# A change to a kernel

A Trainium2 kernel in Tile for eight cores. Each change is traced through the code before it is run; then its result is given, and at the end why.

## The inputs

From the reference program:

~~~python
D_MODEL = 2048
BATCH = 1
SEQ = 256
DEPTH = 2
HEAD_DIM = 128
A_WIDTH = D_MODEL // 2
A_GROUPS = A_WIDTH // 128
CHUNK = 128
B_HEADS = (D_MODEL // 2) // HEAD_DIM
B_WIDTH = B_HEADS * HEAD_DIM
DILATED_PAIRS = ((128, 1), (512, 4), (2048, 16))
ATT_BLOCK = 128
C_HEADS = D_MODEL // HEAD_DIM
C_WIDTH = C_HEADS * HEAD_DIM
D_FF = 4 * D_MODEL
N_EVEN = (DEPTH + 1) // 2
N_ODD = DEPTH // 2
RMS_EPS = 1e-6
LN_EPS = 1e-5
kernel_name = "hybrid_gmlp_dilated_stickbreak_trunk"
_drawn_inputs = setup_float32
def setup_float32(seed: int = 0) -> dict:
    key = jax.random.key(0)
    ks = jax.random.split(key, 16)
    f32 = jnp.float32
    def nrm(k, shape, scale):
        return jax.random.normal(k, shape, f32) * scale
    def gain(k, shape):
        return 1.0 + 0.02 * jax.random.normal(k, shape, f32)
    return {
        "x": jax.random.normal(ks[0], (BATCH, SEQ, D_MODEL), f32),
        "norm_pre_mix": gain(ks[1], (DEPTH, D_MODEL)),
        "norm_post_mix": gain(ks[2], (DEPTH, D_MODEL)),
        "norm_pre_ffn": gain(ks[3], (DEPTH, D_MODEL)),
        "norm_post_ffn": gain(ks[4], (DEPTH, D_MODEL)),
        "ab_w_in": nrm(ks[5], (N_EVEN, D_MODEL, 2 * A_WIDTH + 3 * B_WIDTH), D_MODEL ** -0.5),
        "sgu_ln_g": gain(ks[6], (N_EVEN, A_WIDTH)),
        "sgu_ln_b": nrm(ks[7], (N_EVEN, A_WIDTH), 0.02),
        "sgu_w": nrm(ks[8], (N_EVEN, A_GROUPS, CHUNK, CHUNK), CHUNK ** -0.5),
        "sgu_b": 1.0 + nrm(ks[9], (N_EVEN, A_GROUPS, CHUNK), 0.1),
        "ab_w_out": nrm(ks[10], (N_EVEN, A_WIDTH + B_WIDTH, D_MODEL), (A_WIDTH + B_WIDTH) ** -0.5),
        "sb_w_in": nrm(ks[11], (N_ODD, D_MODEL, 3 * C_WIDTH), D_MODEL ** -0.5),
        "sb_w_out": nrm(ks[12], (N_ODD, C_WIDTH, D_MODEL), C_WIDTH ** -0.5),
        "ffn_w1": nrm(ks[13], (DEPTH, D_MODEL, D_FF), D_MODEL ** -0.5),
        "ffn_w2": nrm(ks[14], (DEPTH, D_FF, D_MODEL), D_FF ** -0.5),
    }
def setup_float32(seed=0):
    import zlib
    import numpy as np
    out = dict(_drawn_inputs(seed))
    spreads = {}
    factors = {'norm_post_mix': 2.941,
     'norm_pre_ffn': 3.245,
     'norm_post_ffn': 10.363,
     'sgu_ln_g': 6.931,
     'sgu_ln_b': 7.124}
    for name, (base, spread) in spreads.items():
        noise = np.random.default_rng([zlib.crc32(name.encode()), seed]).standard_normal(out[name].shape)
        drawn = base * np.exp(spread * noise) if base else spread * noise
        out[name] = __import__('jax').numpy.asarray(drawn.astype(out[name].dtype))
    for name, factor in factors.items():
        out[name] = (out[name] * factor).astype(out[name].dtype)
    return out
def setup_inputs():
    return {k: jnp.asarray(v).astype(jnp.bfloat16) for k, v in setup_float32(0).items()}
~~~

## The kernel

This version passes the check below.

~~~python
import numpy as np
import concourse.bass as bass
import concourse.tile as tile
from concourse import mybir
F32 = mybir.dt.float32
BF16 = mybir.dt.bfloat16
ALU = mybir.AluOpType
ACT = mybir.ActivationFunctionType
AX = mybir.AxisListType
G8 = [list(range(8))]
NEG = -1.0e30
SC = 128.0 ** -0.5
EIGHT = ("core_a", "core_b", "hbm")
def input_shard_spec():
    return {
        "ffn_w1": (None, None, EIGHT),
        "ffn_w2": (None, EIGHT, None),
        "sb_w_out": (None, EIGHT, None),
    }
def _constants():
    p = np.arange(128)
    zsel = np.zeros((128, 240), np.float32)
    zsel[p, 112 + p % 16] = 1.0
    gmean = (p[:, None] % 16 == p[None, :] % 16).astype(np.float32) / 2048.0
    ident = np.eye(128, dtype=np.float32)
    d = p[:, None] + 128 - np.arange(256)[None, :]
    cnt = ((d >= 0) & (d <= 128)).astype(np.int64) + ((d >= 0) & (d % 4 == 0)) + ((d >= 0) & (d % 16 == 0))
    lnc = np.where(cnt > 0, np.log(np.maximum(cnt, 1)), NEG).astype(np.float32)
    dist = np.maximum(d, 0).astype(np.float32)
    negu = np.where(p[:, None] >= p[None, :], -1.0, 0.0).astype(np.float32)
    negone = -np.ones((128, 128), np.float32)
    mneg = np.where(p[:, None] >= p[None, :], NEG, 0.0).astype(np.float32)
    tril_t = (p[:, None] <= p[None, :]).astype(np.float32)
    selln = np.zeros((128, 4), np.float32)
    selln[np.arange(32), np.arange(32) % 4] = 1.0 / 1024.0
    slopes = np.exp2(-(np.arange(8, dtype=np.float32) + 1.0)).astype(np.float32)
    return {
        "gm": gmean,
        "id": ident,
        "l0": np.concatenate([ident, selln, lnc, dist], axis=1),
        "b0": np.concatenate([tril_t, zsel, mneg], axis=1),
        "l1": np.concatenate([negu, negone], axis=1),
        "slp": slopes.reshape(8, 1),
    }
def kernel(tc, ins, outs):
    nc = tc.nc
    out = outs[0]
    cst = {n: nc.inline_tensor(np.ascontiguousarray(v), f"c_{n}") for n, v in _constants().items()}
    from contextlib import ExitStack
    es = ExitStack()
    with es:
        P = es.enter_context(tc.sbuf_pool(name="persist", bufs=1))
        W = es.enter_context(tc.sbuf_pool(name="work", bufs=2))
        PA = es.enter_context(tc.psum_pool(name="pacc", bufs=3))
        PT = es.enter_context(tc.psum_pool(name="patt", bufs=2))
        PY = es.enter_context(tc.psum_pool(name="pys", bufs=1))
        PP = es.enter_context(tc.psum_pool(name="ptp", bufs=1))
        PS = es.enter_context(tc.psum_pool(name="psm", bufs=1))
        pid = nc.sync.partition_id()
        dep_info = mybir.DependencyInfo(mybir.DependencyClass.Sync, mybir.DependencyReason.DATA)
        chain = []
        def wdma(o, i, depth=4):
            d = nc.sync.dma_start(out=o, in_=i)
            if len(chain) >= depth:
                tc.add_manual_dep(d.ins, chain[-depth].ins.name, dep_info, reason="throttle")
            chain.append(d)
        xb = [P.tile([128, 256], BF16, name=f"xb{h}") for h in range(2)]
        x32 = [P.tile([128, 256], F32, name=f"x32{h}") for h in range(2)]
        gmt = P.tile([128, 128], F32, name="gmt")
        idt = P.tile([128, 128], BF16, name="idt")
        cl0 = P.tile([128, 644], F32, name="cl0")
        cb0 = P.tile([128, 496], BF16, name="cb0")
        cl1 = P.tile([128, 256], F32, name="cl1")
        slp = P.tile([128, 1], F32, name="slp")
        gm, idb = gmt[:], idt[:]
        idf, selln, lnc, dist = cl0[:, 0:128], cl0[0:32, 128:132], cl0[:, 132:388], cl0[:, 388:644]
        trilt, zsel, mneg = cb0[:, 0:128], cb0[:, 128:368], cb0[:, 368:496]
        negu, negone = cl1[:, 0:128], cl1[:, 128:256]
        gains = {}
        for nm in ("norm_pre_mix", "norm_post_mix", "norm_pre_ffn", "norm_post_ffn"):
            for l in range(2):
                gains[nm, l] = P.tile([128, 256], BF16, name=f"g_{nm}{l}")
        hrecv = [[P.tile([128, 128, 16], BF16, name=f"hr{h}{k}") for k in range(2)] for h in range(2)]
        yrecv = [[P.tile([128, 2048], BF16, name=f"yr{h}{k}") for k in range(2)] for h in range(2)]
        frecv = [P.tile([128, 8, 256], BF16, name=f"fr{h}") for h in range(2)]
        rst = P.tile([32, 128], F32, name="rst")
        lng = P.tile([128, 128], BF16, name="lng")
        lnb = P.tile([128, 128], BF16, name="lnb")
        bs = P.tile([1, 128], BF16, name="bs")
        wsg = P.tile([128, 128], BF16, name="wsg")
        epsr = P.tile([128, 1], F32, name="epsr")
        ones1 = P.tile([1, 128], BF16, name="ones1")
        cc = es.enter_context(tc.collective(
            replica_groups=G8,
            shared_outs=[t[:] for h in range(2) for k in range(2) for t in (hrecv[h][k], yrecv[h][k])]
            + [frecv[0][:], frecv[1][:], rst[:]],
            sems=19))
        sems = list(cc.sems)
        E = mybir.EngineType
        es.enter_context(tc.manual_schedule(engines={E.PE, E.Activation, E.DVE, E.SP}))
        x = ins["x"]
        for h in range(2):
            nc.sync.dma_start(out=xb[h][:],
                              in_=x[0][bass.ds(pid * 16 + 128 * h, 16), :].rearrange("t (j c) -> j t c", j=8))
        def load_gain(eng, nm, l):
            v = ins[nm][l].rearrange("(j c) -> j c", j=8).unsqueeze(1).to_broadcast([8, 16, 256])
            eng.dma_start(out=gains[nm, l][:], in_=v)
        nc.scalar.dma_start(out=gmt[:], in_=cst["gm"][:, :])
        load_gain(nc.scalar, "norm_pre_mix", 0)
        nc.gpsimd.dma_start(out=idt[:], in_=cst["id"][:, :])
        wv0 = ins["ab_w_in"][0].rearrange("(kt p) (s n) -> p kt s n", p=128, s=5)
        win = {}
        wo_src0 = ins["ab_w_out"][0].rearrange("(s q) n -> q s n", s=2)
        wslot = [P.tile([128, 2, 16, 128], BF16, name=f"mix0_{i}", tag=f"mix{i}") for i in range(3)]
        def load_win(nm, s):
            t = wslot[len(win) // 2][:, len(win) % 2]
            for q in range(2):
                wdma(t[:, 8 * q:8 * q + 8, :], wv0[:, 8 * q:8 * q + 8, s, bass.ds(pid * 128, 128)])
            win[nm] = t
        load_win("va", 1)
        load_win("u", 0)
        nc.sync.dma_start(out=cl0[:], in_=cst["l0"][:, :])
        load_win("q", 2)
        nc.sync.dma_start(out=slp[:], in_=cst["slp"][bass.ds(pid, 1), :].to_broadcast([128, 1]))
        nc.sync.dma_start(out=wsg[:], in_=ins["sgu_w"][0][bass.ds(pid, 1)].rearrange("o i j -> (o i) j"))
        nc.gpsimd.dma_start(out=cb0[:], in_=cst["b0"][:, :])
        load_win("k", 3)
        nc.sync.dma_start(out=lng[:], in_=ins["sgu_ln_g"][0:1, bass.ds(pid * 128, 128)].to_broadcast([128, 128]))
        nc.sync.dma_start(out=lnb[:], in_=ins["sgu_ln_b"][0:1, bass.ds(pid * 128, 128)].to_broadcast([128, 128]))
        nc.sync.dma_start(out=bs[:], in_=ins["sgu_b"][0][bass.ds(pid, 1), :])
        load_win("vb", 4)
        wo0 = []
        for n in range(4):
            t = P.tile([128, 2, 512], BF16, name=f"wo{n}", tag=f"wo{n}")
            wdma(t[:], wo_src0[bass.ds(pid * 128, 128), :, 512 * n:512 * n + 512])
            wo0.append(t)
        load_gain(nc.sync, "norm_post_mix", 0)
        load_gain(nc.sync, "norm_pre_ffn", 0)
        def load_ffn(l):
            w1, w2 = [], []
            s1 = ins["ffn_w1"][l].rearrange("(kt p) n -> p kt n", p=128)
            s2 = ins["ffn_w2"][l].rearrange("(kt p) n -> p kt n", p=128)
            for c in range(4):
                t = P.tile([128, 16, 256], BF16, name=f"w1_{l}{c}", tag=f"w1_{c}")
                for q in range(2):
                    wdma(t[:, 8 * q:8 * q + 8, :], s1[:, 8 * q:8 * q + 8, 256 * c:256 * c + 256])
                w1.append(t)
            for c in range(4):
                t = P.tile([128, 8, 512], BF16, name=f"w2_{l}{c}", tag=f"w2_{c}")
                for q in range(2):
                    wdma(t[:, 4 * q:4 * q + 4, :], s2[:, 4 * q:4 * q + 4, 512 * c:512 * c + 512])
                w2.append(t)
            return w1, w2
        def rstd(ss, n):
            ps = PS.tile([128, n], F32, name="ps")
            nc.tensor.matmul(ps[:], lhsT=gm, rhs=ss[:], start=True, stop=True)
            r = W.tile([128, n], F32, name="rr")
            nc.scalar.activation(r[:], ps[:], ACT.Ln, bias=epsr[:])
            nc.scalar.activation(r[:], r[:], ACT.Exp, scale=-0.5)
            return r
        def sumsq(src, ss):
            junk = W.tile([128, 256], F32, name="junk")
            nc.scalar.activation(junk[:], src, ACT.Square, accum_out=ss)
        def scale_h(h, r, gain):
            hb = W.tile([128, 256], BF16, name="hb")
            nc.vector.scalar_tensor_tensor(hb[:], x32[h][:], r, gain[:], ALU.mult, ALU.mult)
            return hb
        def send_h(hb, dst):
            tp = PP.tile([128, 256], BF16, name="tp")
            for c in range(2):
                nc.tensor.transpose(tp[:, 128 * c:128 * c + 128], hb[:, 128 * c:128 * c + 128], idb)
            snd = W.tile([128, 256], BF16, name="snd")
            nc.vector.tensor_copy(snd[:].rearrange("p (t j a) -> p a j t", a=2, j=8),
                                  tp[:].rearrange("p (a j t) -> p a j t", a=2, j=8))
            sem = sems.pop(0)
            cc.remote_dma_broadcast_einops(
                dst[:].rearrange("p (r t) k -> p r (t k)", r=8), snd[:], remote_sem=sem, repeat="R p c -> S p R c")
            cc.wait_inc(sem, 16, acquire=[dst[:]])
        class Norm:
            def __init__(self, h, recv, gpost, gpre=None, dst=None):
                self.h, self.recv, self.gpost, self.gpre, self.dst = h, recv, gpost, gpre, dst
            def s1(self):
                self.ys = PY.tile([128, 256], F32, name="ys")
                for j in range(8):
                    nc.tensor.matmul(self.ys[:], lhsT=zsel[:, 112 - 16 * j:240 - 16 * j],
                                     rhs=self.recv[:, 256 * j:256 * j + 256], start=(j == 0), stop=(j == 7))
                self.ss = W.tile([128, 1], F32, name="ss")
                sumsq(self.ys[:], self.ss[:])
            def s2(self):
                r = rstd(self.ss, 1)
                t = W.tile([128, 256], F32, name="yt")
                nc.vector.scalar_tensor_tensor(t[:], self.ys[:], r[:], self.gpost[:], ALU.mult, ALU.mult)
                if self.gpre is None:
                    self.fin(t)
                    return
                nc.vector.tensor_tensor(x32[self.h][:], x32[self.h][:], t[:], ALU.add)
                self.ss = W.tile([128, 1], F32, name="ss")
                sumsq(x32[self.h][:], self.ss[:])
            def s3(self):
                r = rstd(self.ss, 1)
                self.hb = scale_h(self.h, r[:], self.gpre)
            def s4(self):
                send_h(self.hb, self.dst)
            def fin(self, t):
                h = self.h
                xo = W.tile([128, 256], BF16, name="xo")
                nc.vector.tensor_tensor(xo[:], x32[h][:], t[:], ALU.add)
                sem = sems.pop(0)
                cc.remote_dma_broadcast_einops(frecv[h][:], xo[:], remote_sem=sem, repeat="R p c -> S p R c")
                cc.wait_inc(sem, 16, acquire=[frecv[h][:]])
                for j in range(8):
                    dst = out[0][128 * h:128 * h + 128, 256 * j:256 * j + 256].rearrange("(r t) c -> t r c", r=8)
                    eng = nc.sync if j % 2 == 0 else nc.scalar
                    eng.dma_start(out=dst, in_=frecv[h][16 * j:16 * j + 16])
        def row_parallel(h, lhs, wchunks, k, hooks={}):
            part = W.tile([128, 2048], BF16, name=f"part{h}", bufs=1)
            nk = len(lhs)
            for n in range(4):
                ps = PA.tile([128, 512], F32, name="acc")
                for i in range(nk):
                    nc.tensor.matmul(ps[:], lhsT=lhs[i], rhs=wchunks[n][:, i, :], start=(i == 0), stop=(i == nk - 1))
                if n % 2 == 0:
                    nc.scalar.copy(part[:, 512 * n:512 * n + 512], ps[:])
                else:
                    nc.vector.tensor_copy(part[:, 512 * n:512 * n + 512], ps[:])
                hooks.get(8 + n, lambda: None)()
            sem = sems.pop(0)
            cc.remote_dma_broadcast_einops(yrecv[h][k][:], part[:], remote_sem=sem, rearrange="R (S t) c -> S (R t) c")
            cc.wait_inc(sem, 16, acquire=[yrecv[h][k][:]])
            return yrecv[h][k]
        def ffn_half(h, hsrc, w1, w2, k, hooks):
            hid = W.tile([128, 8, 128], BF16, name=f"hid{h}", bufs=1)
            for c in range(4):
                ps = PA.tile([128, 512], F32, name="acc")
                for f in range(2):
                    for kt in range(16):
                        nc.tensor.matmul(ps[:, 128 * f:128 * f + 128], lhsT=w1[c][:, kt, 128 * f:128 * f + 128],
                                         rhs=hsrc[:, :, kt], start=(kt == 0), stop=(kt == 15))
                    if f == 1:
                        rl = W.tile([128, 256], F32, name="rl")
                        nc.scalar.activation(rl[:], ps[:, 0:256], ACT.Relu)
                        nc.vector.tensor_tensor(hid[:, 2 * c:2 * c + 2, :].rearrange("p a b -> p (a b)"),
                                                rl[:], rl[:], ALU.mult)
                    hooks.get(2 * c + f, lambda: None)()
            return row_parallel(h, [hid[:, i, :] for i in range(8)], w2, k, hooks)
        nc.vector.memset(epsr[:], 1e-6)
        nc.vector.memset(ones1[:], 1.0)
        nc.scalar.preload_act_table_set("natural_log_exp_and_others")
        ss0 = W.tile([128, 2], F32, name="ss0")
        for h in range(2):
            sumsq(xb[h][:], ss0[:, h:h + 1])
            nc.vector.tensor_copy(x32[h][:], xb[h][:])
        r0 = rstd(ss0, 2)
        hs = [hrecv[0][0], hrecv[1][0]]
        hb0 = [scale_h(h, r0[:, h:h + 1], gains["norm_pre_mix", 0]) for h in range(2)]
        for h in range(2):
            send_h(hb0[h], hs[h])
        def tok_block(w):
            ps = PA.tile([128, 512], F32, name="acc")
            for h in range(2):
                for kt in range(16):
                    nc.tensor.matmul(ps[:, 128 * h:128 * h + 128], lhsT=hs[h][:, :, kt], rhs=w[:, kt, :],
                                     start=(kt == 0), stop=(kt == 15))
            return ps
        def col_block(w):
            ps = PA.tile([128, 512], F32, name="acc")
            for h in range(2):
                for kt in range(16):
                    nc.tensor.matmul(ps[:, 128 * h:128 * h + 128], lhsT=w[:, kt, :], rhs=hs[h][:, :, kt],
                                     start=(kt == 0), stop=(kt == 15))
            return ps
        ps = tok_block(win["va"])
        vg = P.tile([128, 2, 128], F32, name="vg")
        st = P.tile([128, 4], F32, name="st")
        for h in range(2):
            nc.scalar.activation(vg[:, h, :], ps[:, 128 * h:128 * h + 128], ACT.Gelu, accum_out=st[:, 2 * h:2 * h + 1])
            jk = W.tile([128, 128], F32, name="jk")
            nc.scalar.activation(jk[:], vg[:, h, :], ACT.Square, accum_out=st[:, 2 * h + 1:2 * h + 2])
        psu = col_block(win["u"])
        pst = PS.tile([4, 128], F32, name="ps")
        nc.tensor.matmul(pst[:], lhsT=st[:], rhs=idf, start=True, stop=True)
        stT = P.tile([4, 128], F32, name="stT")
        nc.vector.tensor_copy(stT[:], pst[:])
        sem = sems.pop(0)
        cc.remote_dma_broadcast_einops(rst[:], stT[:], remote_sem=sem, repeat="R p c -> S (R p) c")
        cc.wait_inc(sem, 16, acquire=[rst[:]])
        ug = P.tile([128, 256], F32, name="ug")
        nc.scalar.activation(ug[:], psu[:, 0:256], ACT.Gelu)
        nc.scalar.preload_act_table_set("natural_log_exp_and_others")
        bias = P.tile([128, 256], F32, name="bias")
        nslp = P.tile([128, 1], F32, name="nslp")
        ps = col_block(win["q"])
        qT = P.tile([128, 256], BF16, name="qT")
        nc.vector.tensor_copy(qT[:], ps[:, 0:256])
        nc.vector.tensor_scalar_mul(nslp[:], slp[:], -1.0)
        nc.vector.scalar_tensor_tensor(bias[:], dist, nslp[:], lnc, ALU.mult, ALU.add)
        wt = P.tile([128, 128], BF16, name="wt")
        ps = col_block(win["k"])
        kT = P.tile([128, 256], BF16, name="kT")
        nc.vector.tensor_copy(kT[:], ps[:, 0:256])
        tpw = PP.tile([128, 256], BF16, name="tp")
        nc.tensor.transpose(tpw[:, 0:128], wsg[:], idb)
        pbs = []
        sps = []
        for h in range(2):
            nk = 128 * (h + 1)
            sp = PT.tile([128, 512], F32, name="att")
            nc.tensor.matmul(sp[:, 0:nk], lhsT=qT[:, 128 * h:128 * h + 128], rhs=kT[:, 0:nk], start=True, stop=True)
            sps.append(sp)
        for h in range(2):
            nk = 128 * (h + 1)
            sp = sps[h]
            s = W.tile([128, 256], F32, name="s")
            nc.vector.scalar_tensor_tensor(s[:, 0:nk], sp[:, 0:nk], SC, bias[:, 256 - nk:256], ALU.mult, ALU.add)
            nm = W.tile([128, 1], F32, name="nm")
            nc.vector.tensor_reduce(nm[:], s[:, 0:nk], AX.X, ALU.max, negate=True)
            den = W.tile([128, 1], F32, name="den")
            e = W.tile([128, 256], F32, name="e")
            nc.scalar.activation(e[:, 0:nk], s[:, 0:nk], ACT.Exp, bias=nm[:], accum_out=den[:])
            pbs.append((den, e, nk))
        nc.vector.tensor_tensor(wt[:], tpw[:, 0:128], trilt, ALU.mult)
        psl = PS.tile([128, 4], F32, name="ps")
        nc.tensor.matmul(psl[:], lhsT=rst[:], rhs=selln, start=True, stop=True)
        lst = P.tile([128, 2, 2], F32, name="lst")
        nc.vector.tensor_copy(lst[:].rearrange("p a b -> p (a b)"), psl[:])
        var = P.tile([128, 2], F32, name="var")
        nc.vector.tensor_tensor(var[:], lst[:, :, 0], lst[:, :, 0], ALU.mult)
        nc.vector.tensor_tensor(var[:], lst[:, :, 1], var[:], ALU.subtract)
        nc.vector.tensor_scalar(var[:], var[:], 0.0, 1e-5, ALU.max, ALU.add)
        nc.scalar.activation(var[:], var[:], ACT.Ln)
        nc.scalar.activation(var[:], var[:], ACT.Exp, scale=-0.5)
        for i in range(2):
            den, e, nk = pbs[i]
            rd = W.tile([128, 1], F32, name="rd")
            nc.vector.reciprocal(rd[:], den[:])
            pb = W.tile([128, 256], BF16, name="pb")
            nc.vector.tensor_scalar_mul(pb[:, 0:nk], e[:, 0:nk], rd[:])
            pbs[i] = pb
        vn = P.tile([128, 2, 128], F32, name="vn")
        vb16 = P.tile([128, 2, 128], BF16, name="vb16")
        for h in range(2):
            nc.vector.tensor_scalar(vn[:, h, :], vg[:, h, :], lst[:, h, 0:1], var[:, h:h + 1], ALU.subtract, ALU.mult)
            nc.vector.tensor_tensor(vn[:, h, :], vn[:, h, :], lng[:], ALU.mult)
            nc.vector.tensor_tensor(vb16[:, h, :], vn[:, h, :], lnb[:], ALU.add)
        psv = tok_block(win["vb"])
        vv = P.tile([128, 256], BF16, name="vv")
        nc.scalar.copy(vv[:], psv[:, 0:256])
        pT = []
        for h in range(2):
            nk = 128 * (h + 1)
            tp = PP.tile([128, 256], BF16, name="tp")
            for b in range(h + 1):
                nc.tensor.transpose(tp[:, 128 * b:128 * b + 128], pbs[h][:, 128 * b:128 * b + 128], idb)
            pt = P.tile([128, 256], BF16, name=f"pt{h}")
            nc.vector.tensor_copy(pt[:, 0:nk], tp[:, 0:nk])
            pT.append(pt)
        mix = PA.tile([128, 512], F32, name="acc")
        aT = P.tile([128, 256], BF16, name="aT")
        for h in range(2):
            o = mix[:, 128 * h:128 * h + 128]
            nc.tensor.matmul(o, lhsT=vb16[:, h, :], rhs=wt[:], start=True, stop=False)
            nc.tensor.matmul(o, lhsT=ones1[:], rhs=bs[:], start=False, stop=True)
        nc.vector.tensor_tensor(aT[:], mix[:, 0:256], ug[:], ALU.mult)
        oT = P.tile([128, 256], BF16, name="oT")
        for h in range(2):
            po = PT.tile([128, 512], F32, name="att")
            for b in range(h + 1):
                nc.tensor.matmul(po[:, 0:128], lhsT=vv[:, 128 * b:128 * b + 128], rhs=pT[h][:, 128 * b:128 * b + 128],
                                 start=(b == 0), stop=(b == h))
            nc.scalar.copy(oT[:, 128 * h:128 * h + 128], po[:, 0:128])
        yr = [row_parallel(h, [aT[:, 128 * h:128 * h + 128], oT[:, 128 * h:128 * h + 128]], wo0, 0) for h in range(2)]
        ffn0 = load_ffn(0)
        sbw = ins["sb_w_in"][0].rearrange("(kt p) (s n) -> p kt s n", p=128, s=3)
        qkv = []
        for s in range(3):
            t = P.tile([128, 16, 256], BF16, name=f"qkv{s}", tag=f"mix{s}")
            for q in range(2):
                wdma(t[:, 8 * q:8 * q + 8, :], sbw[:, 8 * q:8 * q + 8, s, bass.ds(pid * 256, 256)])
            qkv.append(t)
        for nm, l in (("norm_post_ffn", 0), ("norm_pre_mix", 1), ("norm_post_mix", 1), ("norm_pre_ffn", 1),
                      ("norm_post_ffn", 1)):
            load_gain(nc.sync, nm, l)
        nc.sync.dma_start(out=cl1[:], in_=cst["l1"][:, :])
        def mid(h, y, l, kind, k):
            if kind == "mix":
                return Norm(h, y, gains["norm_post_mix", l], gains["norm_pre_ffn", l], hrecv[h][k])
            return Norm(h, y, gains["norm_post_ffn", l], gains["norm_pre_mix", l + 1], hrecv[h][k])
        nA = mid(0, yr[0], 0, "mix", 1)
        nB = mid(1, yr[1], 0, "mix", 1)
        for s in (nA.s1, nA.s2, nA.s3, nA.s4, nB.s1, nB.s2, nB.s3, nB.s4):
            s()
        yA = ffn_half(0, nA.dst, *ffn0, 1, {})
        wo1 = []
        sbo = ins["sb_w_out"][0].rearrange("(s p) n -> p s n", p=128)
        for n in range(4):
            t = P.tile([128, 2, 512], BF16, name=f"wo1{n}", tag=f"wo{n}")
            wdma(t[:], sbo[:, :, 512 * n:512 * n + 512])
            wo1.append(t)
        nA = mid(0, yA, 0, "ffn", 0)
        yB = ffn_half(1, nB.dst, *ffn0, 1, {2: nA.s1, 3: nA.s2, 5: nA.s3, 6: nA.s4})
        ffn1 = load_ffn(1)
        nB = mid(1, yB, 0, "ffn", 0)
        q1, k1, v1 = {}, {}, {}
        def qk_half(h, s, hd, ps):
            for kt in range(16):
                nc.tensor.matmul(ps[:, 128 * hd:128 * hd + 128], lhsT=qkv[s][:, kt, 128 * hd:128 * hd + 128],
                                 rhs=hrecv[h][0][:, :, kt], start=(kt == 0), stop=(kt == 15))
        def q_half(h):
            ps = PA.tile([128, 512], F32, name="acc")
            for hd in range(2):
                qk_half(h, 0, hd, ps)
            q1[h] = P.tile([128, 256], BF16, name=f"q1{h}")
            nc.vector.tensor_scalar_mul(q1[h][:], ps[:, 0:256], SC)
        def k_half(h):
            ps = PA.tile([128, 512], F32, name="acc")
            for hd in range(2):
                qk_half(h, 1, hd, ps)
            k1[h] = P.tile([128, 256], BF16, name=f"k1{h}")
            nc.vector.tensor_copy(k1[h][:], ps[:, 0:256])
        def v_half(h):
            ps = PA.tile([128, 512], F32, name="acc")
            for kt in range(16):
                nc.tensor.matmul(ps[:, 0:256], lhsT=hrecv[h][0][:, :, kt], rhs=qkv[2][:, kt, :],
                                 start=(kt == 0), stop=(kt == 15))
            v1[h] = P.tile([128, 256], BF16, name=f"v1{h}")
            nc.vector.tensor_copy(v1[h][:], ps[:, 0:256])
        class Stick:
            def __init__(self, h):
                self.h, self.n = h, 256 * (h + 1)
            def z_(self):
                h, n = self.h, self.n
                z = self.z = PT.tile([128, 512], F32, name="att")
                for b in range(h + 1):
                    for hd in range(2):
                        o = z[:, 256 * b + 128 * hd:256 * b + 128 * hd + 128]
                        diag = b == h
                        nc.tensor.matmul(o, lhsT=k1[b][:, 128 * hd:128 * hd + 128],
                                         rhs=q1[h][:, 128 * hd:128 * hd + 128],
                                         start=(b == 0 and hd == 0), stop=not diag, skip_group_check=True)
                        if diag:
                            nc.tensor.matmul(o, lhsT=idb, rhs=mneg, start=False, stop=True, skip_group_check=True)
                a = W.tile([128, 512], F32, name="sa")
                nc.scalar.activation(a[:, 0:n], z[:, 0:n], ACT.Abs)
                e = W.tile([128, 512], F32, name="se")
                nc.scalar.activation(e[:, 0:n], a[:, 0:n], ACT.Exp, scale=-1.0)
                nc.scalar.activation(e[:, 0:n], e[:, 0:n], ACT.Ln, bias=1.0)
                self.sp = W.tile([128, 512], F32, name="ssp")
                nc.vector.scalar_tensor_tensor(self.sp[:, 0:n], z[:, 0:n], 0.0, e[:, 0:n], ALU.max, ALU.add)
            def u_(self):
                h, n, z, sp = self.h, self.n, self.z, self.sp
                nc.tensor.matmul(z[:, 0:n], lhsT=negu, rhs=sp[:, 0:n], start=False, stop=(h == 0), skip_group_check=True)
                if h == 1:
                    nc.tensor.matmul(z[:, 0:256], lhsT=negone, rhs=sp[:, 256:512], start=False, stop=True,
                                     skip_group_check=True)
                self.w = W.tile([128, 512], BF16, name="sw")
                nc.scalar.activation(self.w[:, 0:n], z[:, 0:n], ACT.Exp)
            def pv_(self):
                h = self.h
                po = PA.tile([128, 512], F32, name="acc")
                for hd in range(2):
                    for b in range(h + 1):
                        nc.tensor.matmul(po[:, 128 * hd:128 * hd + 128], lhsT=v1[b][:, 128 * hd:128 * hd + 128],
                                         rhs=self.w[:, 256 * b + 128 * hd:256 * b + 128 * hd + 128],
                                         start=(b == 0), stop=(b == h))
                o1 = P.tile([128, 256], BF16, name=f"o1{h}")
                nc.scalar.copy(o1[:], po[:, 0:256])
                self.o = [o1[:, 0:128], o1[:, 128:256]]
        sA, sB = Stick(0), Stick(1)
        q_half(0)
        k_half(0)
        nB.s1()
        sA.z_()
        nB.s2()
        v_half(0)
        sA.u_()
        nB.s3()
        sA.pv_()
        nB.s4()
        yA = row_parallel(0, sA.o, wo1, 0)
        nA = mid(0, yA, 1, "mix", 1)
        q_half(1)
        k_half(1)
        nA.s1()
        sB.z_()
        nA.s2()
        v_half(1)
        nA.s3()
        sB.u_()
        nA.s4()
        sB.pv_()
        yB = row_parallel(1, sB.o, wo1, 0)
        nB = mid(1, yB, 1, "mix", 1)
        yA = ffn_half(0, nA.dst, *ffn1, 1, {2: nB.s1, 3: nB.s2, 5: nB.s3, 6: nB.s4})
        nA = Norm(0, yA, gains["norm_post_ffn", 1])
        yB = ffn_half(1, nB.dst, *ffn1, 1, {2: nA.s1, 4: nA.s2})
        nB = Norm(1, yB, gains["norm_post_ffn", 1])
        nB.s1()
        nB.s2()
~~~

## The check

Each version is built for the chip and then run in the instruction-level simulator with its race detector on. The run must end, and the outputs must be finite and agree with the reference within bounds. A version can fail by a data race, a semaphore race, a deadlock, NaN or inf, wrong values, a read of memory that it has not written, or a refusal by the build. The simulator fills memory that was never written with NaN and refuses most reads of bytes that still belong to an earlier tile. Tile gives a tile its slot at its first write; tiles of one tag take their slots in the order in which the code first writes them, while other ready work may be reordered; a deadlock over slots is found when the kernel is built.

## Change 1, to the kernel above

~~~diff
--- before.py
+++ after.py
@@ -36,9 +36,9 @@
     slopes = np.exp2(-(np.arange(8, dtype=np.float32) + 1.0)).astype(np.float32)
     return {
         "gm": gmean,
-        "id": ident,
-        "l0": np.concatenate([ident, selln, lnc, dist], axis=1),
-        "b0": np.concatenate([tril_t, zsel, mneg], axis=1),
+        "l0": np.concatenate([selln, lnc], axis=1),
+        "b0": np.concatenate([ident, tril_t, dist], axis=1),
+        "b1": np.concatenate([zsel, mneg], axis=1),
         "l1": np.concatenate([negu, negone], axis=1),
         "slp": slopes.reshape(8, 1),
     }
@@ -56,25 +56,28 @@
         PY = es.enter_context(tc.psum_pool(name="pys", bufs=1))
         PP = es.enter_context(tc.psum_pool(name="ptp", bufs=1))
         PS = es.enter_context(tc.psum_pool(name="psm", bufs=1))
-        pid = nc.sync.partition_id()
         dep_info = mybir.DependencyInfo(mybir.DependencyClass.Sync, mybir.DependencyReason.DATA)
         chain = []
-        def wdma(o, i, depth=4):
+        def wdma(o, i, depth=4, gate=None):
             d = nc.sync.dma_start(out=o, in_=i)
+            if gate is not None:
+                tc.add_manual_dep(d.ins, gate.ins.name, dep_info, reason="gate")
             if len(chain) >= depth:
                 tc.add_manual_dep(d.ins, chain[-depth].ins.name, dep_info, reason="throttle")
             chain.append(d)
         xb = [P.tile([128, 256], BF16, name=f"xb{h}") for h in range(2)]
         x32 = [P.tile([128, 256], F32, name=f"x32{h}") for h in range(2)]
         gmt = P.tile([128, 128], F32, name="gmt")
-        idt = P.tile([128, 128], BF16, name="idt")
-        cl0 = P.tile([128, 644], F32, name="cl0")
-        cb0 = P.tile([128, 496], BF16, name="cb0")
+        idft = P.tile([128, 128], F32, name="idft")
+        cl0 = P.tile([128, 260], F32, name="cl0")
+        cb0 = P.tile([128, 512], BF16, name="cb0")
+        cb1 = P.tile([128, 368], BF16, name="cb1")
         cl1 = P.tile([128, 256], F32, name="cl1")
         slp = P.tile([128, 1], F32, name="slp")
-        gm, idb = gmt[:], idt[:]
-        idf, selln, lnc, dist = cl0[:, 0:128], cl0[0:32, 128:132], cl0[:, 132:388], cl0[:, 388:644]
-        trilt, zsel, mneg = cb0[:, 0:128], cb0[:, 128:368], cb0[:, 368:496]
+        gm, idf = gmt[:], idft[:]
+        selln, lnc = cl0[0:32, 0:4], cl0[:, 4:260]
+        idb, trilt, dist = cb0[:, 0:128], cb0[:, 128:256], cb0[:, 256:512]
+        zsel, mneg = cb1[:, 0:240], cb1[:, 240:368]
         negu, negone = cl1[:, 0:128], cl1[:, 128:256]
         gains = {}
         for nm in ("norm_pre_mix", "norm_post_mix", "norm_pre_ffn", "norm_post_ffn"):
@@ -94,20 +97,22 @@
             replica_groups=G8,
             shared_outs=[t[:] for h in range(2) for k in range(2) for t in (hrecv[h][k], yrecv[h][k])]
             + [frecv[0][:], frecv[1][:], rst[:]],
-            sems=19))
+            sems=27))
         sems = list(cc.sems)
         E = mybir.EngineType
         es.enter_context(tc.manual_schedule(engines={E.PE, E.Activation, E.DVE, E.SP}))
         x = ins["x"]
-        for h in range(2):
-            nc.sync.dma_start(out=xb[h][:],
-                              in_=x[0][bass.ds(pid * 16 + 128 * h, 16), :].rearrange("t (j c) -> j t c", j=8))
         def load_gain(eng, nm, l):
             v = ins[nm][l].rearrange("(j c) -> j c", j=8).unsqueeze(1).to_broadcast([8, 16, 256])
             eng.dma_start(out=gains[nm, l][:], in_=v)
-        nc.scalar.dma_start(out=gmt[:], in_=cst["gm"][:, :])
-        load_gain(nc.scalar, "norm_pre_mix", 0)
-        nc.gpsimd.dma_start(out=idt[:], in_=cst["id"][:, :])
+        nc.sync.dma_start(out=gmt[:], in_=cst["gm"][:, :])
+        load_gain(nc.sync, "norm_pre_mix", 0)
+        nc.gpsimd.dma_start(out=cb0[:], in_=cst["b0"][:, :])
+        pid = nc.sync.partition_id()
+        pid_a = nc.scalar.partition_id()
+        for h in range(2):
+            nc.scalar.dma_start(out=xb[h][:],
+                                in_=x[0][bass.ds(pid_a * 16 + 128 * h, 16), :].rearrange("t (j c) -> j t c", j=8))
         wv0 = ins["ab_w_in"][0].rearrange("(kt p) (s n) -> p kt s n", p=128, s=5)
         win = {}
         wo_src0 = ins["ab_w_out"][0].rearrange("(s q) n -> q s n", s=2)
@@ -115,7 +120,7 @@
         def load_win(nm, s):
             t = wslot[len(win) // 2][:, len(win) % 2]
             for q in range(2):
-                wdma(t[:, 8 * q:8 * q + 8, :], wv0[:, 8 * q:8 * q + 8, s, bass.ds(pid * 128, 128)])
+                wdma(t[:, 8 * q:8 * q + 8, :], wv0[:, 8 * q:8 * q + 8, s, bass.ds(pid * 128, 128)], 2)
             win[nm] = t
         load_win("va", 1)
         load_win("u", 0)
@@ -123,7 +128,6 @@
         load_win("q", 2)
         nc.sync.dma_start(out=slp[:], in_=cst["slp"][bass.ds(pid, 1), :].to_broadcast([128, 1]))
         nc.sync.dma_start(out=wsg[:], in_=ins["sgu_w"][0][bass.ds(pid, 1)].rearrange("o i j -> (o i) j"))
-        nc.gpsimd.dma_start(out=cb0[:], in_=cst["b0"][:, :])
         load_win("k", 3)
         nc.sync.dma_start(out=lng[:], in_=ins["sgu_ln_g"][0:1, bass.ds(pid * 128, 128)].to_broadcast([128, 128]))
         nc.sync.dma_start(out=lnb[:], in_=ins["sgu_ln_b"][0:1, bass.ds(pid * 128, 128)].to_broadcast([128, 128]))
@@ -134,23 +138,33 @@
             t = P.tile([128, 2, 512], BF16, name=f"wo{n}", tag=f"wo{n}")
             wdma(t[:], wo_src0[bass.ds(pid * 128, 128), :, 512 * n:512 * n + 512])
             wo0.append(t)
+        nc.sync.dma_start(out=cb1[:], in_=cst["b1"][:, :])
         load_gain(nc.sync, "norm_post_mix", 0)
         load_gain(nc.sync, "norm_pre_ffn", 0)
-        def load_ffn(l):
+        def load_ffn(l, pieces, depth, gates={}):
             w1, w2 = [], []
             s1 = ins["ffn_w1"][l].rearrange("(kt p) n -> p kt n", p=128)
             s2 = ins["ffn_w2"][l].rearrange("(kt p) n -> p kt n", p=128)
+            i = 0
             for c in range(4):
                 t = P.tile([128, 16, 256], BF16, name=f"w1_{l}{c}", tag=f"w1_{c}")
-                for q in range(2):
-                    wdma(t[:, 8 * q:8 * q + 8, :], s1[:, 8 * q:8 * q + 8, 256 * c:256 * c + 256])
+                m = 16 // pieces
+                for q in range(pieces):
+                    wdma(t[:, m * q:m * q + m, :], s1[:, m * q:m * q + m, 256 * c:256 * c + 256], depth, gates.get(i))
+                    i += 1
                 w1.append(t)
             for c in range(4):
                 t = P.tile([128, 8, 512], BF16, name=f"w2_{l}{c}", tag=f"w2_{c}")
-                for q in range(2):
-                    wdma(t[:, 4 * q:4 * q + 4, :], s2[:, 4 * q:4 * q + 4, 512 * c:512 * c + 512])
+                m = 8 // pieces
+                for q in range(pieces):
+                    wdma(t[:, m * q:m * q + m, :], s2[:, m * q:m * q + m, 512 * c:512 * c + 512], depth, gates.get(i))
+                    i += 1
                 w2.append(t)
             return w1, w2
+        def warm(n):
+            ps = PA.tile([128, 512], F32, name="acc")
+            for _ in range(n):
+                nc.tensor.matmul(ps[:], lhsT=idb, rhs=cb0[:], start=True, stop=True)
         def rstd(ss, n):
             ps = PS.tile([128, n], F32, name="ps")
             nc.tensor.matmul(ps[:], lhsT=gm, rhs=ss[:], start=True, stop=True)
@@ -180,37 +194,56 @@
             def __init__(self, h, recv, gpost, gpre=None, dst=None):
                 self.h, self.recv, self.gpost, self.gpre, self.dst = h, recv, gpost, gpre, dst
             def s1(self):
-                self.ys = PY.tile([128, 256], F32, name="ys")
+                h = self.h
+                ys = PY.tile([128, 256], F32, name="ys")
                 for j in range(8):
-                    nc.tensor.matmul(self.ys[:], lhsT=zsel[:, 112 - 16 * j:240 - 16 * j],
-                                     rhs=self.recv[:, 256 * j:256 * j + 256], start=(j == 0), stop=(j == 7))
-                self.ss = W.tile([128, 1], F32, name="ss")
-                sumsq(self.ys[:], self.ss[:])
+                    nc.tensor.matmul(ys[:], lhsT=zsel[:, 112 - 16 * j:240 - 16 * j],
+                                     rhs=self.recv[j // 4][:, 256 * j:256 * j + 256], start=(j == 0), stop=(j == 7))
+                self.ss = W.tile([128, 4], F32, name="ss")
+                self.yg = W.tile([128, 256], F32, name="yg")
+                nc.vector.tensor_tensor(self.yg[:], ys[:], self.gpost[:], ALU.mult)
+                sumsq(ys[:], self.ss[:, 0:1])
+                if self.gpre is not None:
+                    jv = W.tile([128, 256], F32, name="jv")
+                    nc.vector.scalar_tensor_tensor(jv[:], x32[h][:], 2.0, self.yg[:], ALU.mult, ALU.mult,
+                                                   accum_out=self.ss[:, 2:3])
+                    sumsq(self.yg[:], self.ss[:, 1:2])
+                    nc.vector.tensor_copy(self.ss[:, 3:4], xss[h][:])
             def s2(self):
-                r = rstd(self.ss, 1)
-                t = W.tile([128, 256], F32, name="yt")
-                nc.vector.scalar_tensor_tensor(t[:], self.ys[:], r[:], self.gpost[:], ALU.mult, ALU.mult)
-                if self.gpre is None:
-                    self.fin(t)
+                h = self.h
+                n = 1 if self.gpre is None else 4
+                ps = PS.tile([128, n], F32, name="ps")
+                nc.tensor.matmul(ps[:], lhsT=gm, rhs=self.ss[:, 0:n], start=True, stop=True)
+                r = W.tile([128, 1], F32, name="rr")
+                nc.scalar.activation(r[:], ps[:, 0:1], ACT.Ln, bias=epsr[:])
+                nc.scalar.activation(r[:], r[:], ACT.Exp, scale=-0.5)
+                if n == 1:
+                    xo = W.tile([128, 256], BF16, name="xo")
+                    nc.vector.scalar_tensor_tensor(xo[:], self.yg[:], r[:], x32[h][:], ALU.mult, ALU.add)
+                    self.fin(xo)
                     return
-                nc.vector.tensor_tensor(x32[self.h][:], x32[self.h][:], t[:], ALU.add)
-                self.ss = W.tile([128, 1], F32, name="ss")
-                sumsq(x32[self.h][:], self.ss[:])
-            def s3(self):
-                r = rstd(self.ss, 1)
-                self.hb = scale_h(self.h, r[:], self.gpre)
+                m = W.tile([128, 4], F32, name="ms")
+                nc.vector.tensor_copy(m[:], ps[:])
+                v = W.tile([128, 1], F32, name="mv")
+                nc.vector.scalar_tensor_tensor(v[:], m[:, 1:2], r[:], m[:, 2:3], ALU.mult, ALU.add)
+                nc.vector.scalar_tensor_tensor(v[:], v[:], r[:], m[:, 3:4], ALU.mult, ALU.add)
+                nc.vector.tensor_scalar_max(v[:], v[:], 0.0)
+                r2 = W.tile([128, 1], F32, name="r2")
+                nc.scalar.activation(r2[:], v[:], ACT.Ln, bias=epsr[:])
+                nc.scalar.activation(r2[:], r2[:], ACT.Exp, scale=-0.5)
+                nc.vector.scalar_tensor_tensor(x32[h][:], self.yg[:], r[:], x32[h][:], ALU.mult, ALU.add)
+                self.hb = scale_h(h, r2[:], self.gpre)
             def s4(self):
                 send_h(self.hb, self.dst)
-            def fin(self, t):
+                sumsq(x32[self.h][:], xss[self.h][:])
+            def fin(self, xo):
                 h = self.h
-                xo = W.tile([128, 256], BF16, name="xo")
-                nc.vector.tensor_tensor(xo[:], x32[h][:], t[:], ALU.add)
                 sem = sems.pop(0)
                 cc.remote_dma_broadcast_einops(frecv[h][:], xo[:], remote_sem=sem, repeat="R p c -> S p R c")
                 cc.wait_inc(sem, 16, acquire=[frecv[h][:]])
                 for j in range(8):
                     dst = out[0][128 * h:128 * h + 128, 256 * j:256 * j + 256].rearrange("(r t) c -> t r c", r=8)
-                    eng = nc.sync if j % 2 == 0 else nc.scalar
+                    eng = nc.scalar if j % 2 and h else nc.sync
                     eng.dma_start(out=dst, in_=frecv[h][16 * j:16 * j + 16])
         def row_parallel(h, lhs, wchunks, k, hooks={}):
             part = W.tile([128, 2048], BF16, name=f"part{h}", bufs=1)
@@ -222,12 +255,15 @@
                 if n % 2 == 0:
                     nc.scalar.copy(part[:, 512 * n:512 * n + 512], ps[:])
                 else:
-                    nc.vector.tensor_copy(part[:, 512 * n:512 * n + 512], ps[:])
+                    last = nc.vector.tensor_copy(part[:, 512 * n:512 * n + 512], ps[:])
+                    c0 = 512 * (n - 1)
+                    dst = yrecv[h][k][:, c0:c0 + 1024]
+                    sem = sems.pop(0)
+                    cc.remote_dma_broadcast_einops(dst, part[:, c0:c0 + 1024], remote_sem=sem,
+                                                   rearrange="R (S t) c -> S (R t) c")
+                    cc.wait_inc(sem, 16, acquire=[dst])
                 hooks.get(8 + n, lambda: None)()
-            sem = sems.pop(0)
-            cc.remote_dma_broadcast_einops(yrecv[h][k][:], part[:], remote_sem=sem, rearrange="R (S t) c -> S (R t) c")
-            cc.wait_inc(sem, 16, acquire=[yrecv[h][k][:]])
-            return yrecv[h][k]
+            return [yrecv[h][k], yrecv[h][k], last]
         def ffn_half(h, hsrc, w1, w2, k, hooks):
             hid = W.tile([128, 8, 128], BF16, name=f"hid{h}", bufs=1)
             for c in range(4):
@@ -245,10 +281,13 @@
             return row_parallel(h, [hid[:, i, :] for i in range(8)], w2, k, hooks)
         nc.vector.memset(epsr[:], 1e-6)
         nc.vector.memset(ones1[:], 1.0)
+        xss = [P.tile([128, 1], F32, name=f"xss{h}") for h in range(2)]
+        nc.vector.tensor_copy(idf, idb)
         nc.scalar.preload_act_table_set("natural_log_exp_and_others")
         ss0 = W.tile([128, 2], F32, name="ss0")
         for h in range(2):
             sumsq(xb[h][:], ss0[:, h:h + 1])
+            nc.vector.tensor_copy(xss[h][:], ss0[:, h:h + 1])
             nc.vector.tensor_copy(x32[h][:], xb[h][:])
         r0 = rstd(ss0, 2)
         hs = [hrecv[0][0], hrecv[1][0]]
@@ -339,9 +378,8 @@
         vn = P.tile([128, 2, 128], F32, name="vn")
         vb16 = P.tile([128, 2, 128], BF16, name="vb16")
         for h in range(2):
-            nc.vector.tensor_scalar(vn[:, h, :], vg[:, h, :], lst[:, h, 0:1], var[:, h:h + 1], ALU.subtract, ALU.mult)
-            nc.vector.tensor_tensor(vn[:, h, :], vn[:, h, :], lng[:], ALU.mult)
-            nc.vector.tensor_tensor(vb16[:, h, :], vn[:, h, :], lnb[:], ALU.add)
+            nc.vector.scalar_tensor_tensor(vn[:, h, :], vg[:, h, :], lst[:, h, 0:1], lng[:], ALU.subtract, ALU.mult)
+            nc.vector.scalar_tensor_tensor(vb16[:, h, :], vn[:, h, :], var[:, h:h + 1], lnb[:], ALU.mult, ALU.add)
         psv = tok_block(win["vb"])
         vv = P.tile([128, 256], BF16, name="vv")
         nc.scalar.copy(vv[:], psv[:, 0:256])
@@ -369,7 +407,7 @@
                                  start=(b == 0), stop=(b == h))
             nc.scalar.copy(oT[:, 128 * h:128 * h + 128], po[:, 0:128])
         yr = [row_parallel(h, [aT[:, 128 * h:128 * h + 128], oT[:, 128 * h:128 * h + 128]], wo0, 0) for h in range(2)]
-        ffn0 = load_ffn(0)
+        ffn0 = load_ffn(0, 2, 4, {5: yr[0][2]})
         sbw = ins["sb_w_in"][0].rearrange("(kt p) (s n) -> p kt s n", p=128, s=3)
         qkv = []
         for s in range(3):
@@ -387,9 +425,15 @@
             return Norm(h, y, gains["norm_post_ffn", l], gains["norm_pre_mix", l + 1], hrecv[h][k])
         nA = mid(0, yr[0], 0, "mix", 1)
         nB = mid(1, yr[1], 0, "mix", 1)
-        for s in (nA.s1, nA.s2, nA.s3, nA.s4, nB.s1, nB.s2, nB.s3, nB.s4):
-            s()
-        yA = ffn_half(0, nA.dst, *ffn0, 1, {})
+        warm(6)
+        nA.s1()
+        warm(3)
+        nA.s2()
+        warm(8)
+        nA.s4()
+        nB.s1()
+        warm(6)
+        yA = ffn_half(0, nA.dst, *ffn0, 1, {0: nB.s2, 3: nB.s4})
         wo1 = []
         sbo = ins["sb_w_out"][0].rearrange("(s p) n -> p s n", p=128)
         for n in range(4):
@@ -397,8 +441,8 @@
             wdma(t[:], sbo[:, :, 512 * n:512 * n + 512])
             wo1.append(t)
         nA = mid(0, yA, 0, "ffn", 0)
-        yB = ffn_half(1, nB.dst, *ffn0, 1, {2: nA.s1, 3: nA.s2, 5: nA.s3, 6: nA.s4})
-        ffn1 = load_ffn(1)
+        yB = ffn_half(1, nB.dst, *ffn0, 1, {2: nA.s1, 3: nA.s2, 6: nA.s4})
+        ffn1 = load_ffn(1, 4, 2)
         nB = mid(1, yB, 0, "ffn", 0)
         q1, k1, v1 = {}, {}, {}
         def qk_half(h, s, hd, ps):
@@ -473,7 +517,6 @@
         nB.s2()
         v_half(0)
         sA.u_()
-        nB.s3()
         sA.pv_()
         nB.s4()
         yA = row_parallel(0, sA.o, wo1, 0)
@@ -484,13 +527,12 @@
         sB.z_()
         nA.s2()
         v_half(1)
-        nA.s3()
         sB.u_()
         nA.s4()
         sB.pv_()
         yB = row_parallel(1, sB.o, wo1, 0)
         nB = mid(1, yB, 1, "mix", 1)
-        yA = ffn_half(0, nA.dst, *ffn1, 1, {2: nB.s1, 3: nB.s2, 5: nB.s3, 6: nB.s4})
+        yA = ffn_half(0, nA.dst, *ffn1, 1, {2: nB.s1, 3: nB.s2, 6: nB.s4})
         nA = Norm(0, yA, gains["norm_post_ffn", 1])
         yB = ffn_half(1, nB.dst, *ffn1, 1, {2: nA.s1, 4: nA.s2})
         nB = Norm(1, yB, gains["norm_post_ffn", 1])
~~~

### Trace

1. The hunks in order.
 - `_constants`: `id` is dropped; `l0` is now 260 wide (selln, lnc), `b0` 512 (ident, tril_t, dist), and a new `b1` 368 (zsel, mneg).
 - Tiles: `idt` goes; `idft` F32, `cb1` BF16 [128,368], `cb0` [128,512] and `cl0` [128,260] appear. `wdma` gains `gate`. `pid` moves.
 - Collective `sems` goes from 19 to 27.
 - Load order: `gmt` and the first gain go to `nc.sync`, `xb` to `nc.scalar` with `pid_a`, `cb0` to first on `nc.gpsimd`. `load_win` gets depth 2.
 - `cb1` is loaded by `nc.sync` after `wo0`.
 - `load_ffn` takes pieces, depth and gates; `warm` is new (tag `acc`).
 - `Norm`: `ys`, `yg`, `jv`, `ss` [128,4], `xss`, `ms`, `mv`, `r2`; s3 is gone.
 - `fin`: takes `xo` and alters the output queues.
 - `row_parallel`: two sends per call, and a list is returned.
 - Setup: `xss` is created, and `idf` is copied from `idb`.
 - The LN affine is fused into two instructions per half.
 - Call sites: gates, warm calls and hooks.

2. Constant columns. `l0`: selln is 4 columns and lnc 256, so `cl0[0:32, 0:4]` and `cl0[:, 4:260]` match. `b0`: ident 0:128, tril 128:256, dist 256:512 match. `b1`: zsel 0:240, mneg 240:368 match. Is `dist` damaged by BF16? It holds integers 0 to 127+128 = 255, and bf16 with 8 significant bits holds all integers to 256 exactly. It feeds only `scalar_tensor_tensor(bias[:], dist, nslp[:], lnc, ...)` with an F32 output. That closes.

3. Source dtypes of the constant loads. Every value in `_constants` is F32: `zsel = np.zeros((128, 240), np.float32)`, and `mneg` ends in `.astype(np.float32)`. Concatenating them keeps float32, and `nc.inline_tensor(np.ascontiguousarray(v), ...)` receives that array with no conversion. The loads are:
 - `gmt`, `cl0`, `cl1`, `slp`: F32 to F32 on `nc.sync`, no cast.
 - `cb0`: F32 to BF16 on `nc.gpsimd`, a cast on the software path.
 - `cb1`: `nc.sync.dma_start(out=cb1[:], in_=cst["b1"][:, :])`, with `cb1 = P.tile([128, 368], BF16, name="cb1")`.
 Is the last one a casting DMA on a hardware queue? The source is 4 bytes per element, the destination 2, and the shapes are both [128,368]. The Trainium skill's DMA page says that a cast during DMA, meaning source dtype unequal to destination dtype, belongs to the GpSimd software path only, and that the restriction is enforced at build time. Before the change both BF16 constants (`idt`, `cb0`) went through `nc.gpsimd`; zsel and mneg were in that `cb0`. The move to `nc.sync` therefore makes an illegal operand pair. No view reinterprets either side. This is a refusal on every schedule.

4. Other moved DMAs for the same question. `gmt` is F32 from F32. The gain and `xb` loads are BF16 from BF16 inputs, as `setup_inputs` casts to bfloat16. `pid_a` comes from `nc.scalar`, the engine that issues the `xb` loads. `pid` is assigned before `load_win`, its first use. These close.

5. Semaphore count. The old uses: 2 first sends, 1 for `rst`, 8 `row_parallel` calls, 6 `s4` sends, 2 `fin`: 19. Each `row_parallel` now pops at n=1 and n=3, adding 8: 27, which equals `sems=27`. At n=1 `c0 = 0`, at n=3 `c0 = 1024`; each send covers columns that the two copies of that pair wrote. `acquire=[dst]` names the same half, and `self.recv[j // 4][:, 256 * j:...]` reads j=0..3 from the first half and j=4..7 from the second. Both list entries are the same tile. That closes.

6. Norm arithmetic. The mean of (x + r·yg)² is r²·Σyg² + r·Σ2x·yg + Σx², each through `gm` with 1/2048. Columns: 0 ys², 1 yg², 2 cross term, 3 `xss`. The code computes (m1·r + m2)·r + m3, which agrees. `xss` is first written by `nc.vector.tensor_copy(xss[h][:], ss0[:, h:h + 1])` and rewritten in `s4` after `x32` is updated in `s2`. The next s1 of that half comes later in each call list, for instance hooks 2, 3, 6. For the final Norm n is 1, so only the column that was written is read. That closes, and so does the use of one PSUM input per Vector instruction (`ys` with SBUF `gpost`).

7. Slots. `ys` (one buffer) is now read only in s1. `yg` has two buffers: in the first layer-0 block nA writes one and consumes it in s2 before nB.s1 writes the second. `warm` takes an `acc` slot with no later reader, and its operands come from `cb0`, loaded at the start. `ps` of `psm` is consumed inside s2. No cycle appears.

8. Gate. `{5: yr[0][2]}` makes `ffn0` piece 5 wait for the last `part0` copy on VectorE. That copy needs `wo0`, the mixer weights and constants, all issued before piece 5 on the SP queue; nothing it needs is queued behind piece 5. No deadlock. `load_ffn(1, 4, 2)` gives m=4 for w1 and m=2 for w2, so the pieces cover 16 and 8.

9. Affine: ((vg − mean)·lng)·var + lnb equals the old order of products up to rounding. `idf` is written by `nc.vector.tensor_copy(idf, idb)` before the `pst` matmul reads it. That closes.

10. Space, in bytes per partition. Persistent tiles before the late ones: 54768 for inputs, constants, gains and receive buffers. With mix slots 24576, wo 8192, w1 and w2 65536: 153072. Mixer tiles 8960 and q1/k1/v1/o1 4096: 166128. Work pool: 44032, in which `yg` and `jv` add 4096 and `yt` leaves 2048. About 26 narrow slots at 32 bytes add 832. The sum is near 210992, against about 208 KiB. It fits, with about 2000 to spare.

11. Weighing. The arithmetic, the semaphore count, the slots and the space close. What remains is the float32 to BF16 load of `cb1` from the SP queue, met while the kernel is built and independent of schedule. The forecast is that the build refuses the kernel at that DMA.

Verdict before the run: the build refuses it (chance of passing: 4 in 100).

### Result

The version was refused by the build.

~~~text
ValueError: only gpsimd can initiate dmas that cast (dtypes that differ, or float32r to float32r), but attempted to cast in_=AP(tensor=DRamTensorHandle(name='c_b1', shape=VecI64([128, 368]), dtype=dt.float32, base_partition=0, manual_sbuf_range=None, manual_base_name=None, donated_from=None), offset=0, ap=[[368, 128], [1, 368]], const_val=None, runtime_checks=(), dep_tracking_offset=None) to out=AP(tensor=Tile(name='cb1_123', shape=VecI64([128, 368]), dtype=dt.bfloat16, base_partition=0, manual_sbuf_range=None, manual_base_name=None, donated_from=None), offset=0, ap=[[368, 128], [1, 368]], const_val=None, runtime_checks=(), dep_tracking_offset=None)
~~~

## Trying a fix

Step 3 found this fault: the message's `c_b1`, float32 [128, 368], is the `in_` and `cb1_123`, bfloat16, is the `out` of the load issued by `nc.sync`. The repair issues this one cast from GpSimd, keeping the new constant split and tile dtypes.

~~~diff
--- before.py
+++ after.py
@@ -139,5 +139,5 @@
             wdma(t[:], wo_src0[bass.ds(pid * 128, 128), :, 512 * n:512 * n + 512])
             wo0.append(t)
-        nc.sync.dma_start(out=cb1[:], in_=cst["b1"][:, :])
+        nc.gpsimd.dma_start(out=cb1[:], in_=cst["b1"][:, :])
         load_gain(nc.sync, "norm_post_mix", 0)
         load_gain(nc.sync, "norm_pre_ffn", 0)
~~~

The cast then has the issuer that `cb0` already uses, and Tile still makes the readers of `zsel` and `mneg` wait for it. No tile, byte or semaphore count changes. The other hardware-queue loads match in dtype. The build stopped early, so the accumulator output of the new `scalar_tensor_tensor`, the 27 semaphores and about 2000 spare bytes of SBUF remain unproven; the rest of the trace makes a pass likely. Chance of passing: 82 in 100.

The patched version passed the check.

The pass confirms that the cast issued from GpSimd is accepted, and settles the forecast's doubts about the accumulator output, the 27 semaphores and the space for the build and the simulator; the patched version was not run on a chip. The patch cures the fault and adds no order between engines. It gives up only the SP queue for `cb1`. A bfloat16 `b1` in DRAM would also need no cast.

## Why change 1 failed

The rule is that a DMA that casts, here one whose source and destination dtypes differ, may be issued only from GpSimd; it stands in the message, and the Trainium skill's DMA page states it as enforced at build time. In the earlier kernel `zsel` and `mneg` were part of `cb0`, and `nc.gpsimd.dma_start(out=cb0[:], in_=cst["b0"][:, :])` kept their cast legal.

On a chip. The build refuses this version, so no program exists and nothing reaches a chip.

The trace in hindsight. Step 3 decided it and holds. Step 9 holds: the fused lines multiply by lng first and var second, the old ones the other way round, and the values agree up to rounding. Step 2 is false in "It feeds only": `warm` also reads `dist`, through `rhs=cb0[:]`, though nothing reads that result. Step 8 is false in placing every constant on the SP queue: `cb0`, with `idb`, `trilt` and `dist`, is loaded by `nc.gpsimd`, and the `xb` loads are on `nc.scalar`; these too come ahead of the gate in the code and do not wait on piece 5, so its conclusion stands. Step 5's count, 2 + 1 + 8 + 6 + 2 = 19 and 27 with eight more, holds on recount. Step 10 does not itemise its sums, but they hold on recount from the printed tiles: 8 narrow persistent tiles and 9 narrow work tags of two buffers make its 26 narrow slots. The patched version's pass settles the doubts about space, slots, the gate and the semaphore count for the build and the simulator, since the repair leaves those lines as they were.

To carry over. When a change issues a DMA from `nc.sync` or `nc.scalar`, whether it is new, moved or split off, compare the dtypes of its source and destination, since these queues may not cast; by the message, float32r to float32r counts as a cast too.
